# A change to a kernel

A Trainium2 kernel in Tile. Each change is traced through the code before it is run; then its result is given, and at the end why.

## The inputs

From the reference program:

~~~python
D_MODEL = 1024
BATCH = 1
SEQ = 1024
DEPTH = 1
N_MIXERS = 2
EPS = 1e-6
N_MEM = 256
MEM_HEADS = 4
MEM_HEAD_DIM = 64
MEM_WIDTH = MEM_HEADS * MEM_HEAD_DIM
MIX_WIDTH = D_MODEL - MEM_WIDTH
ML_HEADS = 4
ML_V_DIM = MIX_WIDTH // ML_HEADS
ML_QK_DIM = ML_V_DIM // 2
ML_CONV = 4
ML_CHUNK = 128
ML_IN_WIDTH = 2 * ML_HEADS * ML_QK_DIM + 2 * MIX_WIDTH + 2 * ML_HEADS + MEM_WIDTH
MLA_HEADS = 12
MLA_NOPE = 64
MLA_ROPE = 32
MLA_V = MIX_WIDTH // MLA_HEADS
MLA_Q_RANK = 384
MLA_KV_RANK = 256
MLA_IN_WIDTH = MLA_Q_RANK + MLA_KV_RANK + MLA_ROPE + MEM_WIDTH
ROPE_THETA = 10000.0
Q_BLOCK = 128
D_FF = 4 * D_MODEL
kernel_name = 'hybrid_mlstm_mla_memory_trunk'
F32 = jnp.float32
_drawn_inputs = setup_inputs
def setup_inputs(seed: int = 0) -> dict:
    key = jax.random.key(seed)
    ks = jax.random.split(key, 32)
    def dense(k, fi, fo):
        return jax.random.normal(k, (fi, fo), F32) * (fi ** -0.5)
    def gain(k, *shape):
        return 1.0 + 0.02 * jax.random.normal(k, shape, F32)
    x = jax.random.normal(ks[0], (BATCH, SEQ, D_MODEL), F32)
    mem = jax.random.normal(ks[1], (BATCH, N_MEM, D_MODEL), F32)
    positions = (jax.random.randint(ks[2], (BATCH, 1), 0, 1024, dtype=jnp.int32)
                 + jnp.arange(SEQ, dtype=jnp.int32)[None, :])
    return {
        'x': x,
        'mem': mem,
        'positions': positions,
        'mem_norm': gain(ks[3], D_MODEL),
        'w_mem_kv': dense(ks[4], D_MODEL, 2 * MEM_WIDTH),
        'norm_mix0': gain(ks[5], D_MODEL),
        'w_in0': dense(ks[6], D_MODEL, ML_IN_WIDTH),
        'b_igate0': 0.1 * jax.random.normal(ks[7], (ML_HEADS,), F32),
        'b_fgate0': jnp.linspace(3.0, 6.0, ML_HEADS, dtype=F32) + 0.1 * jax.random.normal(ks[8], (ML_HEADS,), F32),
        'w_conv0': jax.random.normal(ks[9], (ML_CONV, 2 * ML_HEADS * ML_QK_DIM), F32) * (ML_CONV ** -0.5),
        'w_hnorm0': gain(ks[10], ML_HEADS, ML_V_DIM),
        'w_out0': dense(ks[11], D_MODEL, D_MODEL),
        'norm_ffn0': gain(ks[12], D_MODEL),
        'w_ff1_0': dense(ks[13], D_MODEL, D_FF),
        'w_ff2_0': dense(ks[14], D_FF, D_MODEL),
        'norm_mix1': gain(ks[15], D_MODEL),
        'w_in1': dense(ks[16], D_MODEL, MLA_IN_WIDTH),
        'w_qnorm1': gain(ks[17], MLA_Q_RANK),
        'w_uq1': dense(ks[18], MLA_Q_RANK, MLA_HEADS * (MLA_NOPE + MLA_ROPE)),
        'w_kvnorm1': gain(ks[19], MLA_KV_RANK),
        'w_ukv1': dense(ks[20], MLA_KV_RANK, MLA_HEADS * (MLA_NOPE + MLA_V)),
        'w_out1': dense(ks[21], D_MODEL, D_MODEL),
        'norm_ffn1': gain(ks[22], D_MODEL),
        'w_ff1_1': dense(ks[23], D_MODEL, D_FF),
        'w_ff2_1': dense(ks[24], D_FF, D_MODEL),
        'final_norm': gain(ks[25], D_MODEL),
    }
def setup_inputs(seed=0):
    import zlib
    import numpy as np
    out = dict(_drawn_inputs(seed))
    spreads = {}
    factors = {'mem_norm': 8.0,
     'norm_mix0': 3.179,
     'b_igate0': 64.0,
     'w_hnorm0': 64.284,
     'norm_ffn0': 11.645,
     'final_norm': 22.371}
    for name, (base, spread) in spreads.items():
        noise = np.random.default_rng([zlib.crc32(name.encode()), seed]).standard_normal(out[name].shape)
        drawn = base * np.exp(spread * noise) if base else spread * noise
        out[name] = __import__('jax').numpy.asarray(drawn.astype(out[name].dtype))
    for name, factor in factors.items():
        out[name] = (out[name] * factor).astype(out[name].dtype)
    return out
~~~

## The kernel

This version passes the check below. Parts that the changes do not touch are left out, as marked.

~~~python
from contextlib import ExitStack
import concourse.bass as bass
import concourse.tile as tile
from concourse import mybir
from concourse.masks import make_identity
from concourse._compat import with_exitstack
F32 = mybir.dt.float32
F32R = mybir.dt.float32r
AF = mybir.ActivationFunctionType
ALU = mybir.AluOpType
AX = mybir.AxisListType
P = 128
D = 1024
KB = D // P
S = 1024
HT = 512
TPH = HT // P
NMEM = 256
H = 4
DK = 96
DV = 192
VA = DV + 2
VCOL = 2 * DV + 4
DFF = 4096
NPAIR = DFF // (2 * P)
NCH = NPAIR // 2
EPS = 1e-6
SQK = 0.25 * DK ** -0.5
SMEM = 64 ** -0.5
@with_exitstack
def trunk_kernel(ctx, tc, a, out):
    nc = tc.nc
    V, A, G, T = nc.vector, nc.scalar, nc.gpsimd, nc.tensor
    const = ctx.enter_context(tc.tile_pool(name="const", bufs=1))
    wpool = ctx.enter_context(tc.tile_pool(name="w", bufs=1))
    qkx = ctx.enter_context(tc.tile_pool(name="qkx", bufs=2))
    cm = ctx.enter_context(tc.tile_pool(name="cm", bufs=2))
    psum = ctx.enter_context(tc.tile_pool(name="ps", bufs=8, space=bass.MemoryType.PSUM))
    dram = ctx.enter_context(tc.tile_pool(name="dr", bufs=2, space=bass.MemoryType.DRAM))
    def ps(name):
        return psum.tile([P, 512], F32, tag="ps", name=name)
    small = const.tile([P, 4 * KB + 32], F32, name="small")
    nc.scalar.dma_start(small[:, :4 * KB + 24], a["cols"])
    ones = const.tile([P, P], F32, name="ones")
    V.memset(ones, 1.0)
    spare = const.tile([P, 1], F32, name="spare")
    A.activation(spare, ones[:, :1], AF.Tanh)
    warm = ps("warm")
    for _ in range(8):
        T.matmul(warm[:, :P], lhsT=ones, rhs=ones, start=True, stop=True)
    ident = const.tile([P, P], F32, name="ident")
    make_identity(nc, ident)
    tri = const.tile([P, P], F32, name="tri")
    G.affine_select(tri, ones, pattern=[[1, P]], compare_op=ALU.is_ge, fill=0.0,
                    base=0, channel_multiplier=-1)
    last = cm.tile([P, P], F32, name="last", bufs=1)
    G.affine_select(last, ones, pattern=[[0, P]], compare_op=ALU.is_ge, fill=0.0,
                    base=-(P - 1), channel_multiplier=1)
    ones_r = cm.tile([P, P], F32R, name="ones_r", bufs=1)
    V.tensor_copy(ones_r, ones)
    mhalf = const.tile([P, 16], F32, name="mhalf")
# ... lines 62 to 64 left out
    gbias = const.tile([P, 2 * H], F32, name="gbias")
    xa = const.tile([P, 2, KB, HT], F32R, name="xa")
    queue = []
    def first_part_of(dst, src):
        if queue:
            with tc.issue_after(queue.pop()):
                i = A.activation(dst, src, AF.Copy)
            queue.append(i.ins)
        else:
            A.activation(dst, src, AF.Copy)
    def load_w(src, n, name, pool=None, engine=G):
        raw = wpool.tile([P, 512], F32, tag="raw", name=f"r_{name}", bufs=4)
        nc.sync.dma_start(raw[:, :n], src)
        if pool:
            w = pool.tile([P, 2, 2, 512], F32R, tag="hb", name=f"w_{name}", bufs=10)
            w = w[:, :, 0]
        else:
            w = wpool.tile([P, 2, 512], F32R, tag="w", name=f"w_{name}", bufs=5)
# ... lines 83 to 86 left out
        return w
    def mm3(out, lh, ll, rh, rl, start, stop, goes_on=False, keep=lambda i: None):
        keep(T.matmul(out, lhsT=lh, rhs=rh, start=start, stop=False, skip_group_check=goes_on))
        keep(T.matmul(out, lhsT=lh, rhs=rl, start=False, stop=False, skip_group_check=goes_on))
        keep(T.matmul(out, lhsT=ll, rhs=rh, start=False, stop=stop, skip_group_check=goes_on))
    def split(hi, lo, src):
        A.activation(hi, src, AF.Copy)
        V.tensor_tensor(lo, src, hi, ALU.subtract)
    def split_scaled(hi, lo, src, col):
        A.activation(hi, src, AF.Copy, scale=col)
        V.scalar_tensor_tensor(lo, src, col, hi, ALU.mult, ALU.subtract)
    def add_square(acc, src, first, nm):
        n = src.shape[-1]
        if first:
            A.activation(acc[:, :n], src, AF.Square)
        else:
            sq = cm.tile([P, HT], F32, tag="tmp", name=f"sq_{nm}")
            A.activation(sq[:, :n], src, AF.Square)
            V.tensor_tensor(acc[:, :n], acc[:, :n], sq[:, :n], ALU.add)
    def rms(acc, n, nm, parts=None):
# ... lines 107 to 114 left out
        t = cm.tile([P, HT], F32, tag="tmp", name=f"rt_{nm}")
        V.transpose(t[:, :n], p[:, :n])
        c = cm.tile([P, 2, 16], F32, tag="rms_c", name=f"rc_{nm}")
# ... lines 118 to 120 left out
        r = cm.tile([P, HT], F32, tag="rms_r", name=f"rr_{nm}")
        V.transpose(r[:, :n], c[:, 1, :nb].unsqueeze(2).broadcast_to([P, nb, 32]))
        return r, c[:, 1, :]
    def fast_rms(sums, n, nm):
# ... lines 125 to 128 left out
        t = cm.tile([P, HT], F32, tag="tmp", name=f"rt_{nm}")
        V.transpose(t[:, :n], p[:, :n])
        c = cm.tile([P, 88], F32, tag="rms_o", name=f"rc_{nm}")[:, :48].rearrange("p (i b) -> p i b", i=3)
# ... lines 132 to 138 left out
        r = cm.tile([P, HT], F32, tag="rms_r", name=f"rr_{nm}")
        V.transpose(r[:, :n], y.unsqueeze(2).broadcast_to([P, nb, 32]))
        return r
    def rms_cols(c, n, nm):
        nt = n // P
        r = cm.tile([P, TPH], F32, tag="rms_k", name=f"rk_{nm}")
        cv = c[:, :4 * nt].rearrange("p (t q) -> p t q", q=4)
        for q in range(4):
            V.tensor_copy(r[32 * q:32 * q + 32, :nt], cv[32 * q:32 * q + 32, :, q])
        return r
    x1d = dram.tile([2, P, KB, HT], F32, tag="x1d", name="x1d", bufs=1)
    hd = dram.tile([NPAIR, P, 7, HT], F32, tag="hd", name="hd", bufs=1)
    later = []
    def wait(n):
        for _ in range(n):
            yield
    def run(dense, side=(), every=1, finish=True):
        side = iter(side)
        for i, _ in enumerate(dense):
            if i % every == every - 1:
                next(side, None)
            if later:
                later.pop(0)()
        if finish:
            for _ in side:
                pass
    def seq(*gens):
        for g in gens:
            yield from g
    att = ExitStack()
    mem = att.enter_context(tc.tile_pool(name="mem", bufs=1))
    at = att.enter_context(tc.tile_pool(name="at", bufs=1))
    kbd = mem.tile([P, 2, 2, 2 * NMEM], F32R, name="kbd")
    vmem = mem.tile([P, 2, 2, 2, 3, 64], F32R, name="vmem")
    halo = at.tile([P, 6, 3], F32, name="halo")
    whn = at.tile([P, H * DV], F32, name="whn")
    st = {}
    def load_x(h, k):
        raw = wpool.tile([P, HT], F32, tag="xr", name=f"x{h}{k}", bufs=2)
        nc.sync.dma_start(raw, a["xT"][h, :, k])
        if h == 0 and k < 2:
            col = g_mix[:, k:k + 1]
            V.tensor_scalar(xa[:, 0, k], raw, col, None, ALU.mult)
            V.scalar_tensor_tensor(xa[:, 1, k], raw, col, xa[:, 0, k], ALU.mult, ALU.subtract)
        else:
            split_scaled(xa[:, 0, k], xa[:, 1, k], raw, g_mix[:, k:k + 1])
        return raw
    def conv(h, b, qk):
        d = b + b // 3
        raw = qk[:, d]
        acc = at.tile([P, HT], F32, tag="cacc", name=f"ca{h}{b}", bufs=2)
        A.activation(acc, raw, AF.Copy, scale=taps[:, b, 3:4])
# ... lines 191 to 198 left out
        th = cm.tile([P, HT], F32, tag="tmp", name=f"ct{h}{b}")
# ... lines 200 to 203 left out
    def project_qk(h):
        qk = qkx.tile([P, 8, HT], F32, tag="qk", name=f"qk{h}")
        st["qk", h] = qk
        acc = cm.tile([P, HT], F32, tag="acc", name=f"acc{h}")
# ... lines 208 to 232 left out
    def project_v(h):
        gi = at.tile([P, H, TPH], F32, tag="gi", name=f"gi{h}")
        gf = at.tile([P, H, TPH], F32, tag="gf", name=f"gf{h}")
        vs = []
        for t in range(TPH):
            v = at.tile([P, H, VA], F32, tag="v", name=f"v{h}{t}", bufs=4)
# ... lines 239 to 259 left out
    def project_o(h, nxt=None):
        gs = [at.tile([P, H, DV], F32, tag="g", name=f"g{h}{t}", bufs=4) for t in range(TPH)]
        st["g", h] = gs
        after = []
        hr = at.tile([P, TPH], F32, tag="hr", name=f"hr{h}", bufs=2)
# ... lines 265 to 287 left out
    def project_qmem(h):
        qm = mem.tile([P, 2, 2, HT], F32R, tag="qm", name=f"qm{h}")
        st["qm", h] = qm
        for b in range(2):
# ... lines 292 to 300 left out
            t = at.tile([P, HT], F32, tag="cacc", name=f"qmt{h}{b}", bufs=2)
# ... lines 302 to 304 left out
    def memory_load():
        xm = qkx.tile([P, KB, 2, NMEM], F32R, tag="qk", name="xm")
        acc = cm.tile([P, HT], F32, tag="acc", name="accm")
        for k in range(KB):
            raw = wpool.tile([P, HT], F32, tag="xr", name=f"xm{k}", bufs=2)
            nc.sync.dma_start(raw[:, :NMEM], a["memT"][:, k])
            split_scaled(xm[:, k, 0], xm[:, k, 1], raw[:, :NMEM], g_mem[:, k:k + 1])
            add_square(acc, raw[:, :NMEM], k == 0, f"m{k}")
            yield
        st["xm"] = xm, acc
    def memory_kv():
        xm, acc = st["xm"]
        zero = at.tile([P, HT], F32, tag="cacc", name="zero", bufs=2)
# ... lines 318 to 332 left out
        for b, p in enumerate(pk):
            t = at.tile([P, HT], F32, tag="cacc", name=f"mkt{b}", bufs=2)
# ... lines 335 to 357 left out
        for t in range(2):
            s = at.tile([P, HT], F32, tag="cacc", name=f"mvt{t}", bufs=2)
            V.tensor_scalar(s[:, :NMEM], pv[t][:, :NMEM], rk[:, t:t + 1], None, ALU.mult)
            s = s[:, :NMEM].rearrange("p (b e d) -> p b e d", b=2, e=2)
            for b in range(2):
                split(vmem[:, t, 0, b, 0::2], vmem[:, t, 1, b, 0::2], s[:, b])
        yield
    def gates(h):
        n = H * TPH
        fl = lambda t: t.rearrange("p h c -> p (h c)")
        nt = lambda nm, bufs=1: at.tile([P, n], F32, tag=nm, name=f"{nm}{h}", bufs=bufs)
        f, ii = fl(st["gf", h]), fl(st["gi", h])
        e, u, l, a_c = nt("ge"), nt("gu"), nt("gl"), nt("ga", 2)
        bp, end = (at.tile([P, 2 * n], F32, tag=nm, name=f"{nm}{h}") for nm in ("gbp", "gend"))
        b_s, pnat, bend, pmax = bp[:, :n], bp[:, n:], end[:, :n], end[:, n:]
        V.scalar_tensor_tensor(e, f, -1.0, f, ALU.mult, ALU.max)
        A.activation(e, e, AF.Exp, scale=-1.0)
        V.tensor_scalar(u, e, 1.0, None, ALU.add)
        A.activation(l, u, AF.Ln)
        V.scalar_tensor_tensor(u, u, -1.0, e, ALU.add, ALU.subtract)
        V.tensor_tensor(l, l, u, ALU.subtract)
        V.scalar_tensor_tensor(l, f, 0.0, l, ALU.min, ALU.subtract)
        yield from wait(3)
        p = ps(f"gb{h}")
        T.matmul(p[:, 0:n], lhsT=tri, rhs=l, start=True, stop=True)
        V.tensor_copy(b_s, p[:, 0:n])
        V.tensor_tensor(a_c, ii, b_s, ALU.subtract)
        yield from wait(2)
        pt = ps(f"ga{h}")
        T.transpose(pt[:n, :P], in_=a_c, identity=ident)
        aT = cm.tile([P, HT], F32, tag="tmp", name=f"gaT{h}")[:n, :2 * P].rearrange("p (i j) -> p i j", i=2)
        V.tensor_copy(aT[:, 0], pt[:n, :P])
        V.tensor_tensor_scan(aT[:, 1], aT[:, 0], aT[:, 0], -3.0e38, ALU.max, ALU.max)
        pd = dram.tile([n, P], F32, tag="pd", name=f"pd{h}")
        nc.sync.dma_start(pd, aT[:, 1])
        yield
        pn = ps(f"gp{h}")
        T.transpose(pn[:, :n], in_=aT[:, 1], identity=ident[:n, :n])
        V.tensor_copy(pnat, pn[:, :n])
        yield
        T.matmul(pn[:, n:3 * n], lhsT=last, rhs=bp, start=True, stop=True)
        V.tensor_copy(end, pn[:, n:3 * n])
        mp = at.tile([P, H, TPH + 1], F32, tag="mprev", name=f"mp{h}", bufs=2)
# ... lines 401 to 404 left out
        for i in range(H):
            V.tensor_tensor_scan(mp[:, i, 1:], pmax[:, i * TPH:(i + 1) * TPH], bend[:, i * TPH:(i + 1) * TPH],
                                 mp[:, i, 0:1], ALU.max, ALU.add)
        st["mp"] = mp
        v3 = lambda t: t.rearrange("p (h c) -> p h c", c=TPH)
        m0 = mp[:, :, :TPH]
        uu, dec, emn, mend = nt("guu", 2), nt("gdec", 2), nt("gemn", 2), nt("gme")
        V.tensor_tensor(v3(mend), m0, v3(pmax), ALU.max)
        V.tensor_tensor(uu, a_c, mend, ALU.subtract)
        A.activation(uu, uu, AF.Exp)
        V.tensor_tensor(v3(dec), m0, v3(mend), ALU.subtract)
        A.activation(dec, dec, AF.Exp)
        V.tensor_tensor(v3(emn), m0, v3(pnat), ALU.max)
        V.tensor_tensor(emn, emn, b_s, ALU.add)
        A.activation(emn, emn, AF.Exp, scale=-1.0)
        st["gt", h] = dict(a=v3(a_c), mp=mp, u=v3(uu), dec=v3(dec), emn=v3(emn), pd=pd)
        yield
    def mlstm_chunk(h, t):
        c = h * TPH + t
        tok = slice(t * P, (t + 1) * P)
        nm = f"{c}"
        qk, v, gt = st["qk", h], st["v", h][t], st["gt", h]
        m = at.tile([P, H, P], F32, tag="m", name=f"m{nm}", bufs=2)
        src = gt["pd"].rearrange("(h c) j -> c h j", c=TPH)[t]
        nc.sync.dma_start(m, src.unsqueeze(0).broadcast_to([P, H, P]))
        V.tensor_tensor(m, m, gt["mp"][:, :, t].unsqueeze(2).broadcast_to([P, H, P]), ALU.max)
        w = at.tile([P, H, P], F32, tag="wt", name=f"wt{nm}", bufs=2)
# ... lines 432 to 435 left out
        if c > 0:
            qa = m
            for i in range(H):
                A.activation(qa[:DK, i], m[:DK, i], AF.Exp, bias=gt["mp"][:DK, i, t:t + 1], scale=-1.0)
            V.scalar_tensor_tensor(qa[:DK], qk[:DK, 0:4, tok], SQK, qa[:DK], ALU.mult, ALU.mult)
        p_s = ps(f"s{nm}")
        for i in range(H):
            T.matmul(p_s[:, i * P:(i + 1) * P], lhsT=qk[:DK, 4 + i, tok], rhs=qk[:DK, i, tok], start=True, stop=True)
        V.scalar_tensor_tensor(w.rearrange("p h j -> p (h j)"), p_s, SQK, w.rearrange("p h j -> p (h j)"),
                               ALU.mult, ALU.mult)
        if c < 2 * TPH - 1:
            pk = ps(f"k{nm}")
            for i in range(H):
                T.transpose(pk[:, i * DK:(i + 1) * DK], in_=qk[:DK, 4 + i, tok], identity=ident[:DK, :DK])
            uk = at.tile([P, H, DK], F32, tag="uk", name=f"uk{nm}", bufs=2)
            V.tensor_tensor(uk, pk[:, :H * DK].rearrange("p (h d) -> p h d", d=DK),
                            gt["u"][:, :, t].unsqueeze(2).broadcast_to([P, H, DK]), ALU.mult)
        yield
        C = st.get("C")
        pn = [ps(f"n{nm}{j}") for j in range(2)]
        for i in range(H):
            o = pn[i // 2][:, (i % 2) * VA:(i % 2) * VA + DV + 1]
            T.matmul(o, lhsT=w[:, i], rhs=v[:, i, :DV + 1], start=True, stop=c == 0)
            if c > 0:
                T.matmul(o, lhsT=qa[:DK, i], rhs=C[:, i, :DV + 1], start=False, stop=True)
        if c < 2 * TPH - 1:
            pc = [ps(f"c{nm}{j}") for j in range(2)]
            C2 = at.tile([DK, H, VA], F32, tag="C", name=f"C{nm}", bufs=2)
            for i in range(H):
                o = pc[i // 2][:DK, (i % 2) * VA:(i % 2) * VA + DV + 1]
                T.matmul(o, lhsT=uk[:, i], rhs=v[:, i, :DV + 1], start=True, stop=True)
                if c == 0:
                    V.tensor_copy(C2[:, i, :DV + 1], o)
                else:
                    V.scalar_tensor_tensor(C2[:, i, :DV + 1], C[:, i, :DV + 1], gt["dec"][:DK, i, t:t + 1], o,
                                           ALU.mult, ALU.add)
            st["C"] = C2
        yield
        y, g = at.tile([P, H * DV], F32, tag="y", name=f"y{nm}", bufs=4), st["g", h][t]
        st["y", h, t] = y
        sc = at.tile([P, 5, H], F32, tag="sc", name=f"sc{nm}", bufs=2)
# ... lines 477 to 486 left out
        V.scalar_tensor_tensor(t1, ss, 1.0 / DV, t1, ALU.mult, ALU.mult)
        V.tensor_scalar(t1, t1, EPS, None, ALU.add)
        G.tensor_tensor(rs, t1, mhalf[:, :H], ALU.pow)
        V.scalar_tensor_tensor(col, rec, 0.5, rs, ALU.mult, ALU.mult)
# ... lines 491 to 493 left out
    def scores(h, t):
        c, tok, qm = h * TPH + t, slice(t * P, (t + 1) * P), st["qm", h]
        cst = at.tile([P, 3, H], F32, tag="cst", name=f"cst{c}", bufs=2)
        nmax, sm, rs = (cst[:, i] for i in range(3))
        prs = []
        for b in range(2):
            own = slice(2 * b, 2 * b + 2)
            p = ps(f"cs{c}{b}")
            mm3(p, qm[:, b, 0, tok], qm[:, b, 1, tok], kbd[:, b, 0], kbd[:, b, 1], True, True)
            pv = p.rearrange("p (e m) -> p e m", e=2)
            V.tensor_reduce(nmax[:, own], pv, AX.X, ALU.max)
            V.tensor_scalar(nmax[:, own], nmax[:, own], -SMEM, None, ALU.mult)
            pr = at.tile([P, 2, NMEM], F32, tag="pr", name=f"pr{c}{b}", bufs=2)
            for e in range(2):
# ... lines 508 to 511 left out
            for e in range(2):
                V.tensor_scalar(pr[:, e], pr[:, e], rs[:, 2 * b + e:2 * b + e + 1], None, ALU.mult)
            prs.append(pr)
        return prs
    def transposes(h, t, prs, pT):
        for b in range(2):
            pt = ps(f"ct{h * TPH + t}{b}")
            for e in range(2):
                for mb in range(2):
                    j = 2 * e + mb
                    T.transpose(pt[:, j * P:(j + 1) * P], in_=prs[b][:, e, mb * P:(mb + 1) * P], identity=ident)
            tok = slice(t % 2 * P, t % 2 * P + P)
            split(pT[:, 4 * b:4 * b + 4, 0, tok], pT[:, 4 * b:4 * b + 4, 1, tok],
                  pt.rearrange("p (j t) -> p j t", t=P))
    def values(h, t, pT):
        po = ps(f"co{h * TPH + t}")
        for b in range(2):
            o = po[:, b * 2 * P:(b + 1) * 2 * P]
            for e in range(2):
                for mb in range(2):
                    v = [vmem[:, mb, i, b].rearrange("p a d -> p (a d)")[:, 64 * e:64 * e + P] for i in range(2)]
                    j = 4 * b + 2 * e + mb
                    mm3(o, v[0], v[1], pT[:, j, 0], pT[:, j, 1], j % 4 == 0, j % 4 == 3)
        tok = slice((t - 1) * P, (t + 1) * P)
        V.tensor_copy(st["ym", h][:, :, tok], po.rearrange("p (b t) -> p b t", b=2))
    def tiles(h):
        st["ym", h] = at.tile([P, 2, HT], F32, tag="ym", name=f"ym{h}", bufs=2)
        pT = qkx.tile([P, 2 * H, 2, 2 * P], F32R, tag="qk", name=f"pT{h}")
# ... lines 540 to 549 left out
    def transpose_y(h, k):
        if k < 6:
            p = ps(f"yt{h}{k}")
            for t in range(TPH):
                T.transpose(p[:, t * P:(t + 1) * P], in_=st["y", h, t][:, k * P:(k + 1) * P], identity=ident)
        else:
            p = st["ym", h][:, k - 6]
        split(xa[:, 0, k], xa[:, 1, k], p)
    def project_out(h, nxt=None):
        acc = cm.tile([P, HT], F32, tag="acc", name=f"facc{h}")
        st["facc", h] = acc
        for b in range(KB):
            res = wpool.tile([P, HT], F32, tag="xr", name=f"res{h}{b}", bufs=2)
            nc.sync.dma_start(res, a["xT"][h, :, b])
            p = ps(f"wo{h}{b}")
            for u in range(2):
                w = load_w(a["w_out"][b, u], 512, f"wo{h}{b}{u}")
                for kk in range(4):
                    k = 4 * u + kk
                    c = slice(kk * P, (kk + 1) * P)
                    mm3(p, w[:, 0, c], w[:, 1, c], xa[:, 0, k], xa[:, 1, k], k == 0, k == KB - 1)
                if b == KB - 1 and nxt:
                    for k in range(4 * u, 4 * u + 4):
                        nxt(k)
                if u == 0:
                    yield
            if b == 0:
                x1 = st["x1", h] = qkx.tile([P, KB, HT], F32, tag="qk", name=f"x1{h}")
            V.tensor_tensor(x1[:, b], p, res, ALU.add)
            if h and b == KB - 1:
                sq = st["last_sq"] = cm.tile([P, HT], F32, tag="tmp", name="sq_last")
                st["squared"] = A.activation(sq, x1[:, b], AF.Square).ins
            else:
                add_square(acc, x1[:, b], b == 0, f"f{h}{b}")
            if b % 2:
                nc.sync.dma_start(x1d[h, :, b - 1:b + 1], x1[:, b - 1:b + 1])
            yield
    chunks = lambda h: seq(*(mlstm_chunk(h, t) for t in range(TPH)))
    run(project_qk(0))
    nc.sync.dma_start(gbias, a["gbias"].partition_broadcast(P))
    nc.sync.dma_start(whn, a["whn"].partition_broadcast(P))
    run(project_v(0), memory_load())
    run(seq(memory_kv(), project_qmem(0)), seq(wait(4), gates(0)))
# ... lines 593 to 597 left out
    att.close()
    fp = ctx.enter_context(tc.tile_pool(name="ff", bufs=1))
    def right_tile(nm):
        return fp.tile([P, 2, 2, HT], F32R, tag="hb", name=nm, bufs=10)
    B11, B21, B22, T1, T2 = ([right_tile(f"{nm}_{k}") for k in range(2)] for nm in ("B11", "B21", "B22", "T1", "T2"))
    T3, T4 = ([xa[:, :, k:k + 2] for k in (b, b + 2)] for b in (0, 4))
    gain = lambda b: g_ffn[:, b:b + 1]
    ORDER = ("1", "2", "6", "5", "7", "4", "3")
    BEGUN = 6
    def w_parts(pool, srcs, nm, homes=None, on=None, both=None, on_v="36"):
        raw = {}
        def load(key):
            tag, bufs = ("xr", 2) if key == "22" else ("raw", 4)
            r = wpool.tile([P, 512], F32, tag=tag, name=f"r_{nm}{key}", bufs=bufs)
            nc.sync.dma_start(r, srcs[key])
            raw[key] = r
        if both is not None:
            r = pool.tile([P, 2, 512], F32, tag="hraw", name=f"r_{nm}", bufs=2)
            nc.sync.dma_start(r, both.rearrange("i p c -> p i c"))
            raw["11"], raw["21"] = r[:, 0], r[:, 1]
        for key in srcs:
            if key in raw:
                continue
            if not homes:
                load(key)
            elif key in homes:
                raw[key] = homes[key]
                nc.sync.dma_start(raw[key], srcs[key])
        sums, made = {}, {}
        def comb(key, x, y, op):
            t = pool.tile([P, 512], F32, tag="sum", name=f"{key}_{nm}", bufs=3)
            i = (on or G).tensor_tensor(t, x, y, op)
            if on:
                tc.keep_in_program_order(i)
            sums[key] = t
            return t
        def add_up():
            comb("S1", raw["21"], raw["22"], ALU.add)
            comb("S2", sums["S1"], raw["11"], ALU.subtract)
        if homes:
            add_up()
            comb("S3", raw["11"], raw["21"], ALU.subtract)
        def get(i):
            if i not in made:
                made[i] = make(i, on or lows)
            return made[i]
        lows = None
        def again(*keys):
            nonlocal lows
            lows = V
            for key in keys:
                load(key)
        get.again = again
        def make(i, lows):
            if i == "1":
                src = raw["11"]
            elif i == "2":
                src = raw["12"]
            elif i == "6":
                if "S2" not in sums:
                    add_up()
                src = sums["S2"]
            elif i == "5":
                src = sums["S1"]
            elif i == "7":
                src = sums.get("S3") or comb("S3", raw["11"], raw["21"], ALU.subtract)
            elif i == "4":
                src = raw["22"]
            else:
                src = comb("S4", raw["12"], sums["S2"], ALU.subtract)
            w = wpool.tile([P, 2, 512], F32R, tag="w", name=f"w{i}_{nm}", bufs=5)
            first_part_of(w[:, 0], src)
            engine = lows or (V if i in on_v else G)
            low = engine.tensor_tensor(w[:, 1], src, w[:, 0], ALU.subtract)
            if lows:
                tc.keep_in_program_order(low)
            return w
        return get
    def pair_parts(p, homes=None, on=None):
        return w_parts(fp, {f"{i + 1}{j + 1}": a["w_ff1"][2 * p + i, j] for i in range(2) for j in range(2)},
                       f"a{p}", homes, on, a["w_ff1"][2 * p:2 * p + 2, 0] if p > 1 else None,
                       "3645" if p < BEGUN else "36")
    x0, dense = st["x1", 0], project_out(1)
    hraw = [fp.tile([P, 2, HT], F32, tag="hraw", name=f"hs_{i}", bufs=2) for i in range(2)]
    for i, _ in enumerate(dense):
        if i == 4:
            r = rms(st["facc", 0], HT, "f0", [T2[0][:, i, 0] for i in range(2)])[0]
            tc.keep_in_program_order(A.preload_act_table_set("natural_log_exp_and_others"))
        if i >= 6 and i < 14:
            b = i - 6
            V.scalar_tensor_tensor(x0[:, b], x0[:, b], gain(b), r, ALU.mult, ALU.mult)
            t = (B11 if b < 4 else B21)[b % 4 // 2][:, :, b % 2]
            split(t[:, 0], t[:, 1], x0[:, b])
        if i == 8:
            a0 = pair_parts(0, {"21": hraw[1][:, 0], "22": hraw[1][:, 1], "11": hraw[0][:, 1]})
            a0.again()
    x1_ = st["x1", 1]
    def other_half():
        r = fast_rms([(ones, st["facc", 1]), (ones, st["last_sq"])], HT, "f1")
        keep = tc.keep_in_program_order
        def high(dst, b, src):
            A.activation(dst[b // 2][:, 0, b % 2], src, AF.Copy)
        def low(dst, b, src):
            keep(V.tensor_tensor(dst[b // 2][:, 1, b % 2], src, dst[b // 2][:, 0, b % 2], ALU.subtract))
        def norm(k):
            keep(V.scalar_tensor_tensor(x1_[:, k], x1_[:, k], gain(k), r, ALU.mult, ALU.mult))
        def t1(b):
            keep(V.tensor_tensor(x0[:, b], x1_[:, b], x0[:, b], ALU.subtract))
            high(T1, b, x0[:, b])
        norm(0)
# ... lines 708 to 712 left out
        for b in range(4):
# ... lines 714 to 717 left out
            yield
            keep(V.tensor_tensor(x0[:, b], x1_[:, b + 4], x0[:, b], ALU.subtract))
            high(T2, b, x0[:, b])
            yield
# ... lines 722 to 728 left out
        for b in range(4):
            keep(V.tensor_tensor(x1_[:, b], x1_[:, b + 4], x1_[:, b], ALU.subtract))
            high(T3, b, x1_[:, b])
            yield
# ... lines 733 to 737 left out
        for b in range(4):
            keep(V.tensor_tensor(x0[:, b + 4], x0[:, b + 4], x0[:, b], ALU.subtract))
            high(T4, b, x0[:, b + 4])
            high(B22, b, x1_[:, b + 4])
            yield
            if b:
                low(T4, b - 1, x0[:, b + 3])
                yield
        low(T4, 3, x0[:, 7])
        yield
        for b in range(4):
            low(B22, b, x1_[:, b + 4])
            yield
    right = {"1": B11, "2": B21, "6": T2, "5": T1, "7": T3, "4": T4, "3": B22}
    SLOT = {i: n for n, i in enumerate(ORDER)}
    def product1(bank, w, i, start):
        r = right[i]
        for k in range(4):
            c = slice(k * P, (k + 1) * P)
            mm3(bank, w[:, 0, c], w[:, 1, c], r[k // 2][:, 0, k % 2], r[k // 2][:, 1, k % 2],
                start and k == 0, k == 3, not start, tc.keep_in_program_order)
    def relu_square(dst, src):
        A.activation(dst, src, AF.Relu)
        A.activation(dst, dst, AF.Square)
    class Pair:
        pass
    def early():
        pairs = [Pair() for _ in range(BEGUN)]
        units, steps = {}, None
        def unit(u):
            if u < 2 * BEGUN:
                units[u] = load_w(a["w_ff1"][u // 2 * 2, u % 2], 512, f"e{u}", engine=G if u < 5 else V)
            elif u - 2 * BEGUN < 3:
                a0("657"[u - 2 * BEGUN])
        def sum_up(o):
            tc.keep_in_program_order(V.tensor_tensor(o.s0, o.s0, o.Y, ALU.add))
        for u in range(3):
            unit(u)
        queue.append(st["squared"])
        for u in range(3, 5):
            unit(u)
        for j in range(2 * BEGUN):
            o = pairs[j // 2]
            if j % 2 == 0:
                o.p, o.X = j // 2, ps(f"fX{j // 2}")
                product1(o.X, units.pop(j), "1", True)
                if o.p:
                    tag = ("acc", "acc", "tmp", "tmp", "rms_r")[o.p - 1]
                    o.s0 = cm.tile([P, HT], F32, tag=tag, name=f"hs{o.p}")
                else:
                    o.s0 = hraw[0][:, 0]
                A.activation(o.s0, o.X, AF.Copy)
            else:
                o.Y = ps(f"fY{o.p}")
                if j == 1:
                    steps = other_half()
                    next(steps)
                    with tc.issue_after(st["sum_end"]):
                        product1(o.Y, units.pop(j), "2", True)
                else:
                    product1(o.Y, units.pop(j), "2", True)
            n = 4
            if j:
                unit(j + 4)
                n -= 1
            if j >= 2 and j % 2 == 0:
                sum_up(pairs[j // 2 - 1])
                n -= 1
            if j >= 2:
                for _ in range(n):
                    next(steps, None)
        return pairs, steps, sum_up
    def first_part(p):
        o = begun.get(p) or Pair()
        o.w = pair_parts(p, on=V if p == 1 else None) if p else a0
        if p not in begun:
            o.p, o.X, o.Y, o.Z = p, ps(f"fX{p}"), None, None
            product1(o.X, o.w("1"), "1", True)
        if p > 1:
            o.h = qkx.tile([P, 7, HT], F32, tag="qk", name=f"hq{p}")
            o.s = [o.h[:, SLOT[i]] for i in "173"]
        elif p:
            o.s = [None, hraw[1][:, 1], cm.tile([P, HT], F32, tag="rms_r", name="hs_1")]
        else:
            o.s = [None, hraw[0][:, 1], hraw[1][:, 0]]
        if p in begun:
            o.s[0] = o.s0
        else:
            A.activation(o.s[0], o.X, AF.Copy)
        return o
    def second_part(o):
        if o.p not in begun:
            o.Y = ps(f"fY{o.p}")
            product1(o.Y, o.w("2"), "2", True)
            V.tensor_tensor(o.s[0], o.s[0], o.Y, ALU.add)
            relu_square(o.s[0], o.s[0])
    def third_part(o):
        product1(o.X, o.w("6"), "6", False)
        A.activation(o.s[1], o.X, AF.Copy)
    def product5(o):
        o.Z = ps(f"fZ{o.p}")
        product1(o.Z, o.w("5"), "5", True)
    def product7(o):
        product1(o.X, o.w("7"), "7", False)
        A.activation(o.s[2], o.X, AF.Copy)
    def sixth_part(o):
        if o.p < 2:
            o.h = qkx.tile([P, 7, HT], F32, tag="qk", name=f"hq{o.p}")
        else:
            product7(o)
        h22 = o.h[:, SLOT["3"]]
        V.tensor_tensor(h22, o.s[2], o.Z, ALU.add)
        if o.p in begun:
            relu_square(o.h[:, SLOT["1"]], o.s[0])
        relu_square(h22, h22)
    def fourth_part(o):
        product1(o.X, o.w("4"), "4", False)
        h21 = o.h[:, SLOT["2"]]
        relu_square(h21, o.X)
    def fifth_part(o):
        product1(o.Z, o.w("3"), "3", False)
        h12 = o.h[:, SLOT["7"]]
        V.tensor_tensor(h12, o.s[1], o.Z, ALU.add)
        relu_square(h12, h12)
        if o.p < NPAIR - 2:
            h11, h21, t2, t1, _, t4, h22 = (o.h[:, n] for n in range(7))
            V.tensor_tensor(t1, h12, h11, ALU.subtract)
            V.tensor_tensor(h12, h22, h12, ALU.subtract)
            V.tensor_tensor(t2, h22, t1, ALU.subtract)
            V.tensor_tensor(t4, h21, t2, ALU.subtract)
            nc.sync.dma_start(hd[o.p], o.h)
        else:
            for n in (0, 1, 4, 6):
                nc.sync.dma_start(hd[o.p, :, n], o.h[:, n])
    begun, steps, sum_up = early()
    begun, old = {o.p: o for o in begun}, None
    def go_on(n):
        for _ in range(n):
            next(steps, None)
    for p in range(NPAIR):
        cur = first_part(p)
        if p == 0:
            cur.w.again("12", "22")
            third_part(cur)
            sum_up(begun[BEGUN - 1])
            go_on(4)
            product5(cur)
            go_on(2)
            product7(cur)
        elif p == 1:
            third_part(cur)
            go_on(1)
            product5(cur)
            go_on(3)
            product7(cur)
            go_on(4)
            sixth_part(old)
            fourth_part(old)
            go_on(4)
            sixth_part(cur)
            fifth_part(old)
        elif p in begun:
            third_part(cur)
            fourth_part(old)
            product5(cur)
            fifth_part(old)
            sixth_part(cur)
        else:
            fourth_part(old)
            second_part(cur)
            fifth_part(old)
            third_part(cur)
            product5(cur)
            sixth_part(cur)
        old = cur
    x1 = []
    def load_x1(h):
        x1.append(qkx.tile([P, KB, HT], F32, tag="qk", name=f"xo{h}"))
        for b in range(0, KB, 4):
            nc.sync.dma_start(x1[h][:, b:b + 2], x1d[h, :, b:b + 2])
        for b in range(2, KB, 4):
            nc.sync.dma_start(x1[h][:, b:b + 2], x1d[h, :, b:b + 2])
    def right_parts(c, n):
        raw = fp.tile([P, 2, HT], F32, tag="hraw", name=f"hr{c}{n}", bufs=2)
        nc.sync.dma_start(raw, hd[2 * c:2 * c + 2, :, n].rearrange("q p t -> p q t"))
        t = right_tile(f"hb{c}{n}")
        split(t[:, 0], t[:, 1], raw)
        return t
    def product2(banks, w, r, start):
        for e in range(2):
            for k in range(2):
                c = slice((2 * e + k) * P, (2 * e + k + 1) * P)
                mm3(banks[e], w[:, 0, c], w[:, 1, c], r[:, 0, k], r[:, 1, k], start and k == 0, k == 1, not start)
    def add_out(i, h, o, banks):
        for e in range(2):
            x = x1[h][:, 4 * i + o.ob + e]
            V.tensor_tensor(x, x, banks[e], ALU.add)
    def two(nm, o):
        return [ps(f"{nm}{o.c}{o.ob}{e}") for e in range(2)]
    def quarter_first(c, q, rights):
        o = Pair()
        o.c, o.ob, o.r = c, 2 * q, rights
        o.w = w_parts(fp, {f"{i + 1}{j + 1}": a["w_ff2"][c, q, i, j] for i in range(2) for j in range(2)}, f"b{c}{q}")
        o.X = two("gX", o)
        if "1" not in rights:
            rights["1"] = right_parts(c, SLOT["1"])
        product2(o.X, o.w("1"), rights["1"], True)
        add_out(0, 0, o, o.X)
        return o
    def step(o, i):
        if i not in o.r:
            o.r[i] = right_parts(o.c, SLOT[i])
        if i == "2":
            o.Y = two("gY", o)
            product2(o.Y, o.w(i), o.r[i], True)
            add_out(0, 0, o, o.Y)
        elif i == "6":
            product2(o.X, o.w(i), o.r[i], False)
            add_out(0, 1, o, o.X)
        elif i == "5":
            o.Z = two("gZ", o)
            product2(o.Z, o.w(i), o.r[i], True)
            add_out(1, 1, o, o.Z)
        elif i == "7":
            product2(o.X, o.w(i), o.r[i], False)
            add_out(1, 1, o, o.X)
        elif i == "4":
            product2(o.X, o.w(i), o.r[i], False)
            add_out(1, 0, o, o.X)
        else:
            product2(o.Z, o.w(i), o.r[i], False)
            add_out(0, 1, o, o.Z)
    last_pair, old = old, None
    queue.clear()
    for c in range(NCH - 1):
        rights = {}
        for q in range(2):
            if c == 0 and q == 0:
                rights["1"] = right_parts(c, SLOT["1"])
                load_x1(0)
            cur = quarter_first(c, q, rights)
            if c == 0 and q == 0:
                fourth_part(last_pair)
                rights["2"] = right_parts(c, SLOT["2"])
                fifth_part(last_pair)
                load_x1(1)
            if old:
                step(old, "4")
            step(cur, "2")
            if old:
                step(old, "3")
            for i in ("6", "5", "7"):
                step(cur, i)
            old = cur
    step(old, "4")
    step(old, "3")
    def last_chunk():
        c = NCH - 1
        hs = {(j, h): right_parts(c, n) for (j, h), n in
              {(0, 0): 0, (1, 0): 1, (0, 1): 4, (1, 1): 6}.items()}
        ws, waiting, outs, late = {}, None, [], []
        for h, t0, n in ((0, 0, HT), (1, 0, HT // 2), (1, HT // 2, HT // 2)):
            tok = slice(t0, t0 + n)
            acc = cm.tile([P, HT], F32, tag="acc", name=f"oacc{h}{t0}")
            for b in range(KB):
                i, q, e = b // 4, b // 2 % 2, b % 2
                if t0 == 0 and e == 0:
                    for j in range(2):
                        ws[b, j] = load_w(a["w_ff2"][c, q, i, j], 512, f"f2{b}{j}{h}",
                                          fp if h and b > 3 else None)
                p = ps(f"f2{b}{h}{t0}")
                for j in range(2):
                    w = ws[b - e, j]
                    for k in range(2):
                        cc = slice((2 * e + k) * P, (2 * e + k + 1) * P)
                        mm3(p[:, :n], w[:, 0, cc], w[:, 1, cc], hs[j, h][:, 0, k, tok], hs[j, h][:, 1, k, tok],
                            j == 0 and k == 0, j == 1 and k == 1)
                x = x1[h][:, b, tok]
                V.tensor_tensor(x, x, p[:, :n], ALU.add)
                if b < KB - 2 or t0 == 0:
                    add_square(acc, x, b == 0, f"o{h}{t0}{b}")
                else:
                    sq = fp.tile([P, HT], F32, tag="sum", name=f"sq_o{h}{t0}{b}", bufs=3)
                    A.activation(sq[:, :n], x, AF.Square)
                    late.append(sq)
                if waiting and b == 3:
                    outs.append(finish(*waiting))
            while outs:
                outs.pop()()
            if not late:
                late = fp.tile([P, 2, 2, HT], F32R, tag="hb", name=f"sum_o{h}{t0}", bufs=10)[:, 0]
# ... lines 1029 to 1033 left out
        finish(*waiting)()
    def finish(h, t0, n, sums):
        tok = slice(t0, t0 + n)
        r = fast_rms(sums, n, f"o{h}{t0}")
        on_pool = {(0, 0): range(KB), (1, 0): (0, 1, 3, 4, 5, 7), (1, HT // 2): (3, 7)}[h, t0]
        def write():
            for b in range(KB):
                o = x1[h][:, b, tok]
                A.activation(o, o, AF.Copy, scale=g_fin[:, b:b + 1])
                (G if b in on_pool else V).tensor_tensor(o, o, r[:, :n], ALU.mult)
                if b % 2:
                    nc.sync.dma_start(out[h, :, b - 1:b + 1, tok], x1[h][:, b - 1:b + 1, tok])
        return write
    last_chunk()
def _lay_out(i):
    import numpy as np
    c = np.ascontiguousarray
    def halves(xT, n):
        return c(xT.reshape(KB, P, -1, n).transpose(2, 1, 0, 3))
    def blocks(w):
        n = w.shape[1] // P
        return c(w.reshape(2, 4, P, n, P).transpose(3, 0, 2, 1, 4).reshape(n, 2, P, 512))
    def cols(v):
        return v.reshape(KB, P).T
# ... lines 1058 to 1072 left out
    return {
# ... lines 1074 to 1085 left out
        "w_out": blocks(i["w_out0"]),
        "w_ff1": blocks(i["w_ff1_0"]),
        "w_ff2": c(i["w_ff2_0"].reshape(NCH, 2, 2, P, 2, 2, 2, P).transpose(0, 5, 4, 2, 3, 6, 1, 7)
                   .reshape(NCH, 2, 2, 2, P, 512)),
    }
def kernel(**inputs):
# ... lines 1092 to 1098 left out
    aps = {k: nc.dram_tensor(k, v.shape, mybir.dt.from_np(v.dtype), kind="ExternalInput").ap()
           for k, v in arrays.items()}
    out = nc.dram_tensor("out", (2, P, KB, HT), F32, kind="ExternalOutput").ap()
    with tile.TileContext(nc, schedule_with_timeline_sim=True) as tc:
        trunk_kernel(tc, aps, out)
    r = run_bass_kernel_spmd(nc, [arrays], core_ids=[0])
# ... lines 1105 to 1107 left out
~~~

## The check

Each version is built for the chip and then run in the instruction-level simulator with its race detector on. The run must end, and the outputs must be finite and agree with the reference within bounds. A version can fail by a data race, a semaphore race, a deadlock, NaN or inf, wrong values, a read of memory that it has not written, or a refusal by the build. The simulator fills memory that was never written with NaN and refuses most reads of bytes that still belong to an earlier tile. Tile gives a tile its slot at its first write; tiles of one tag take their slots in the order in which the code first writes them, while other ready work may be reordered; a deadlock over slots is found when the kernel is built.

## Change 1, to the kernel above

~~~diff
--- before.py
+++ after.py
@@ -604,6 +604,7 @@
     gain = lambda b: g_ffn[:, b:b + 1]
     ORDER = ("1", "2", "6", "5", "7", "4", "3")
     BEGUN = 6
+    ROW = [0, 1, 6, 2, 7, 3, 8, 4, 9, 5, *range(10, NPAIR)]
     def w_parts(pool, srcs, nm, homes=None, on=None, both=None, on_v="36"):
         raw = {}
         def load(key):
@@ -675,7 +676,7 @@
         return get
     def pair_parts(p, homes=None, on=None):
         return w_parts(fp, {f"{i + 1}{j + 1}": a["w_ff1"][2 * p + i, j] for i in range(2) for j in range(2)},
-                       f"a{p}", homes, on, a["w_ff1"][2 * p:2 * p + 2, 0] if p > 1 else None,
+                       f"a{p}", homes, on, a["w_ff1"][2 * p:2 * p + 2, 0] if p not in ROW[:3] else None,
                        "3645" if p < BEGUN else "36")
     x0, dense = st["x1", 0], project_out(1)
     hraw = [fp.tile([P, 2, HT], F32, tag="hraw", name=f"hs_{i}", bufs=2) for i in range(2)]
@@ -750,12 +751,15 @@
             yield
     right = {"1": B11, "2": B21, "6": T2, "5": T1, "7": T3, "4": T4, "3": B22}
     SLOT = {i: n for n, i in enumerate(ORDER)}
+    def keep_order(i):
+        tc.keep_in_program_order(i)
+        st["last_product"] = i.ins
     def product1(bank, w, i, start):
         r = right[i]
         for k in range(4):
             c = slice(k * P, (k + 1) * P)
             mm3(bank, w[:, 0, c], w[:, 1, c], r[k // 2][:, 0, k % 2], r[k // 2][:, 1, k % 2],
-                start and k == 0, k == 3, not start, tc.keep_in_program_order)
+                start and k == 0, k == 3, not start, keep_order)
     def relu_square(dst, src):
         A.activation(dst, src, AF.Relu)
         A.activation(dst, dst, AF.Square)
@@ -813,26 +817,34 @@
         if p not in begun:
             o.p, o.X, o.Y, o.Z = p, ps(f"fX{p}"), None, None
             product1(o.X, o.w("1"), "1", True)
-        if p > 1:
-            o.h = qkx.tile([P, 7, HT], F32, tag="qk", name=f"hq{p}")
-            o.s = [o.h[:, SLOT[i]] for i in "173"]
-        elif p:
+        if p == 0:
+            o.s = [None, hraw[0][:, 1], hraw[1][:, 0]]
+        elif p == 1:
             o.s = [None, hraw[1][:, 1], cm.tile([P, HT], F32, tag="rms_r", name="hs_1")]
-        else:
-            o.s = [None, hraw[0][:, 1], hraw[1][:, 0]]
+        elif p == ROW[2]:
+            o.s = [hraw[0][:, 0], None, None]
+        else:
+            home(o)
         if p in begun:
             o.s[0] = o.s0
         else:
             A.activation(o.s[0], o.X, AF.Copy)
         return o
+    def home(o):
+        o.h = qkx.tile([P, 7, HT], F32, tag="qk", name=f"hq{o.p}")
+        o.s = [o.h[:, SLOT[i]] for i in "173"]
     def second_part(o):
-        if o.p not in begun:
-            o.Y = ps(f"fY{o.p}")
-            product1(o.Y, o.w("2"), "2", True)
-            V.tensor_tensor(o.s[0], o.s[0], o.Y, ALU.add)
+        o.Y = ps(f"fY{o.p}")
+        product1(o.Y, o.w("2"), "2", True)
+        V.tensor_tensor(o.s[0], o.s[0], o.Y, ALU.add)
+        if o.p != ROW[2]:
             relu_square(o.s[0], o.s[0])
     def third_part(o):
         product1(o.X, o.w("6"), "6", False)
+        if o.p == ROW[2]:
+            s0 = o.s[0]
+            home(o)
+            relu_square(o.s[0], s0)
         A.activation(o.s[1], o.X, AF.Copy)
     def product5(o):
         o.Z = ps(f"fZ{o.p}")
@@ -850,14 +862,17 @@
         if o.p in begun:
             relu_square(o.h[:, SLOT["1"]], o.s[0])
         relu_square(h22, h22)
+        for n in (0, 6):
+            nc.sync.dma_start(hd[o.p, :, n], o.h[:, n])
     def fourth_part(o):
         product1(o.X, o.w("4"), "4", False)
         h21 = o.h[:, SLOT["2"]]
         relu_square(h21, o.X)
+        nc.sync.dma_start(hd[o.p, :, 1], o.h[:, 1])
     def fifth_part(o):
         product1(o.Z, o.w("3"), "3", False)
         h12 = o.h[:, SLOT["7"]]
-        V.tensor_tensor(h12, o.s[1], o.Z, ALU.add)
+        st["h12"] = V.tensor_tensor(h12, o.s[1], o.Z, ALU.add).ins
         relu_square(h12, h12)
         if o.p < NPAIR - 2:
             h11, h21, t2, t1, _, t4, h22 = (o.h[:, n] for n in range(7))
@@ -865,16 +880,15 @@
             V.tensor_tensor(h12, h22, h12, ALU.subtract)
             V.tensor_tensor(t2, h22, t1, ALU.subtract)
             V.tensor_tensor(t4, h21, t2, ALU.subtract)
-            nc.sync.dma_start(hd[o.p], o.h)
-        else:
-            for n in (0, 1, 4, 6):
-                nc.sync.dma_start(hd[o.p, :, n], o.h[:, n])
+            nc.sync.dma_start(hd[o.p, :, 2:6], o.h[:, 2:6])
+        else:
+            nc.sync.dma_start(hd[o.p, :, 4], o.h[:, 4])
     begun, steps, sum_up = early()
     begun, old = {o.p: o for o in begun}, None
     def go_on(n):
         for _ in range(n):
             next(steps, None)
-    for p in range(NPAIR):
+    for p in ROW:
         cur = first_part(p)
         if p == 0:
             cur.w.again("12", "22")
@@ -893,16 +907,18 @@
             go_on(4)
             sixth_part(old)
             fourth_part(old)
-            go_on(4)
-            sixth_part(cur)
-            fifth_part(old)
+            first = old
         elif p in begun:
             third_part(cur)
             fourth_part(old)
+            fifth_part(old)
             product5(cur)
-            fifth_part(old)
             sixth_part(cur)
         else:
+            if p == ROW[2]:
+                go_on(4)
+                sixth_part(old)
+                fifth_part(first)
             fourth_part(old)
             second_part(cur)
             fifth_part(old)
@@ -942,7 +958,6 @@
         if "1" not in rights:
             rights["1"] = right_parts(c, SLOT["1"])
         product2(o.X, o.w("1"), rights["1"], True)
-        add_out(0, 0, o, o.X)
         return o
     def step(o, i):
         if i not in o.r:
@@ -978,12 +993,19 @@
             cur = quarter_first(c, q, rights)
             if c == 0 and q == 0:
                 fourth_part(last_pair)
-                rights["2"] = right_parts(c, SLOT["2"])
                 fifth_part(last_pair)
                 load_x1(1)
+                rights["2"] = right_parts(c, SLOT["2"])
+                with tc.issue_after(st["h12"]):
+                    add_out(0, 0, cur, cur.X)
+                with tc.issue_after(st["last_product"]):
+                    step(cur, "2")
+            else:
+                add_out(0, 0, cur, cur.X)
             if old:
                 step(old, "4")
-            step(cur, "2")
+            if c or q:
+                step(cur, "2")
             if old:
                 step(old, "3")
             for i in ("6", "5", "7"):
~~~

### Trace

1. The diff, in order.
   - `ROW` reorders the pairs to 0, 1, 6, 2, 7, 3, 8, 4, 9, 5, 10..15.
   - `pair_parts` drops the joint `hraw` load for p in {0, 1, 6}; pair 6 then loads 11, 12, 21 under tag `raw` (4) and 22 under `xr` (2).
   - `keep_order` wraps `keep_in_program_order` and records the last matmul.
   - `first_part`: pair 6 puts `s[0]` in `hraw[0][:, 0]`; `home` takes the `qk` tile.
   - `second_part` loses its `begun` test and skips the squaring for pair 6; `third_part` does `home` and the squaring for pair 6.
   - `sixth_part`, `fourth_part` and `fifth_part` store `hd` in pieces: slots 0 and 6, then 1, then 2:6 (or 4).
   - The main loop moves `go_on(4)`, `sixth_part(1)` and `fifth_part(0)` into pair 6's trip, and moves `fifth_part(old)` ahead of `product5(cur)`.
   - The first quarter's `add_out`, `rights["2"]` and step "2" are reordered under `issue_after`.

2. Coverage. NPAIR = 4096/256 = 16. `ROW` has 10 leading entries, 0..9 each once, then 10..15. Pairs 6..9 are not in `begun` and take the `else` branch; 2..5 take `elif p in begun`. `first` is set at p = 1 and read at p = 6. `second_part` is called only in `else`, so dropping its test changes nothing. The last pair is still 15, as `last_pair` needs.

3. Does pair 6 overwrite live data in `hraw[0][:, 0]`? That half held pair 0's `s0`. Its last read is `relu_square(o.h[:, SLOT["1"]], o.s[0])` in `sixth_part(0)`, in p = 1's trip. The copy from X6 comes in p = 6's `first_part`. Pair 0's `s[1]` is the other half and is read in `fifth_part(0)`. Tile tracks the write after read, so the order is safe.

4. `hraw` slots. `r_a2` is the first new tile, at `first_part(2)`. By then `hs_0` has had its last read (`relu_square(o.s[0], s0)` in `third_part(6)`) and `hs_1` its own (`fifth_part(1)`, in p = 6's trip). Had pair 6 taken a joint tile, both halves would have been held; `p not in ROW[:3]` avoids that.

5. `raw` slots at p = 6. Held before it: 12 of pair 0 (for S4), then 11, 12 and 21 of pair 1. S2 and S3 of pair 1 have freed 11 and 21. So 11_6 and 12_6 get slots, while 21_6 must wait for 12 of pair 0, freed by `S4_a0` in `fifth_part(0)`, later in the code. Can that close a cycle? `S4_a0` runs on GpSimd and needs raw 12, S2 and a `sum` slot.
   - The three `sum` slots hold S2_0, S2_1 and S3_1; S3_1 is free once pair 1's weight 7 is made, which is earlier.
   - The only reader of 21_6 is S1_6 (and S3_6), from `third_part(6)` on.
   - On the sync queue 21_6 may hold back 22_6 and the stores of pairs 0 and 1; `S4_a0` depends on none of them.
   - On GpSimd the low of weight 1 of pair 6 needs 11_6, which has a slot.

   No instruction that `S4_a0` waits for is behind 21_6, so it comes out as a delay only.

6. `xr` has two slots: 22_0 ends at `fourth_part(0)`, so 22_6 replaces it while 22_1 lives. 22_2 follows `fourth_part(1)`, 22_7 follows `fourth_part(6)` in p = 2's trip, and 22_3 follows `fourth_part(2)` in p = 7's.

7. `qk` slots (2). `hq0` is written in `sixth_part(0)`, `hq1` in `sixth_part(1)` after the moved `go_on(4)`; the x tiles end there as before. `fifth_part(0)` stores `hq0`, then `third_part(6)` writes `hq6` in its place. `fifth_part(1)` has come before that, so `hq2` finds a slot. For `hq7`, `fifth_part(6)` is already in p = 2's trip; this is what moving it before `product5` leaves intact. Then `hq3` follows `fifth_part(2)`. At most two are alive at each point.

8. PSUM, 8 banks. After `early`: X0..X5. Pair 0 adds Z0 after Y5 is summed, 7; pair 1 adds Z1, 8. `fourth_part(0)` frees X0, 7. X6 makes 8. `fifth_part(0)` frees Z0 and `fourth_part(1)` frees X1, leaving 6; Y6 makes 7. `fifth_part(1)` frees Z1, then Z6 comes in with X2..X6. Later trips hold fewer. At the end X15, Z15, two X and two Y are 6. It fits.

9. Operands of the moved products. Product "3" reads B22, whose lows are the last steps. `go_on(4)` still precedes `fifth_part(first)`, so `low(B22, ...)` is traced before the read. Pair 6's earlier product "1" reads B11, complete since the `dense` loop. The unseen lines of `other_half` are not moved against each other. The `rms_r` tile of pair 1 lives a little longer; no new tile of that tag comes between.

10. Do the piecewise stores send final values? Slot 0 is final after `relu_square` in `sixth_part` (0..5), `second_part` (7 and up) or `third_part` (6). Slot 6 is squared just before its store. Slot 1 is stored after its own squaring. `fifth_part` writes slots 3, 4, 2 and 5, and only reads 0, 1 and 6, so 2:6 carries everything else. Pairs 14 and 15 store 0, 6, 1 and 4, which `last_chunk` reads as (0, 1, 4, 6). The DRAM tile `hd` orders loads after stores through Tile. The Trainium skill says that DMAs on the same queue are not ordered; semaphores from these tracked dependencies do that here, and the pieces are disjoint.

11. Pair 6's arithmetic. `s[0]` is X, then X + Y in `second_part`, unsquared; `s0 = o.s[0]` is saved before `home` replaces the list, and `relu_square(o.s[0], s0)` writes slot 0. `s[1]` is copied after product 6 into the new tile, and `product7` in `sixth_part` uses the new `s[2]`. The values are unchanged.

12. The first quarter of the second product. `add_out(0, 0, cur, cur.X)` still comes before step "6" accumulates into X, and `x1[0]` was loaded before. `issue_after(st["h12"])` takes a VectorE instruction of `fifth_part(15)`, and `st["last_product"]` its last matmul; both precede the block in program order, so the edges point forward. `queue.clear()` came earlier, so `first_part_of` nests no other edge. Tile `xo1` waits for the stores of `hq15`, all traced before; `rights["2"]` is loaded after it and before step "2". For other quarters the `else` and `if c or q` give each add and step once. The skipped step "4" at the first trip agrees with `old = None`.

13. Weighing: no fault was followed to a failure. The riskiest new access is the load of 21_6, whose slot is released only by a later line. `comb("S4", raw["12"], sums["S2"], ALU.subtract)` for pair 0 closes it, since that does not depend on the load. Next is the reuse of `hraw[0][:, 0]`, closed by `sixth_part(0)`. The forecast is a pass, with a slot deadlock in the build as the main remaining doubt.

Verdict before the run: it passes the check (chance of passing: 86 in 100).

### Result

The version deadlocked.

~~~text
DeadlockException: Deadlock detected!
Tile r_a812_5331 (needed by I-5332, InstDMACopy from kernel.py::613) is waiting for a slot of tag 'raw' of pool 'w' (bufs=4); all of that tag's slots are held by r_a212_4964, r_a312_5220, r_a612_4780, r_a712_5075.
Tile r_a3_5218 (needed by I-5219, InstDMACopy from kernel.py::617) is waiting for a slot of tag 'hraw' of pool 'ff' (bufs=2); all of that tag's slots are held by r_a2_4962, r_a7_5073.
Tile S4_a6_5007 (needed by I-5008, InstTensorTensor from kernel.py::630) is waiting for a slot of tag 'sum' of pool 'ff' (bufs=3); all of that tag's slots are held by S1_a2_4969, S2_a2_4971, S2_a6_4902.
Tile r_a322_5222 (needed by I-5223, InstDMACopy from kernel.py::613) is waiting for a slot of tag 'xr' of pool 'w' (bufs=2); all of that tag's slots are held by r_a222_4966, r_a722_5077.
If the tiles on a line above must be live at the same time, raise bufs= for their tag or give some of them another tag.
  line 1124, in kernel: with tile.TileContext(nc, schedule_with_timeline_sim=True) as tc:
~~~

## Trying a fix

The third line of the message is the root: `S4_a6` waits for a `sum` slot while `S1_a2`, `S2_a2` and `S2_a6` hold all three. In pair 2's trip `third_part(cur)` makes `S1_a2` and `S2_a2`; `S2_a6` is kept for `S4_a6`, made in `fifth_part(old)`. The last reader of `S1_a2` is weight 5 of pair 2, made in `product5(cur)`, which the change put behind `fifth_part(old)`. That weight cannot overtake: its `w` tile comes after weight 3 of pair 6, whose source is `S4_a6`. The `raw`, `hraw` and `xr` lines only follow from this stall. Trips 3, 4 and 5 share the slip and the lines. A repair can free `S1` of the current pair before `S4` of the old one, without a fourth `sum` slot, whose space is not shown. Putting `product5(cur)` first does so.

~~~diff
--- before.py
+++ after.py
@@ -912,6 +912,6 @@
             third_part(cur)
             fourth_part(old)
+            product5(cur)
             fifth_part(old)
-            product5(cur)
             sixth_part(cur)
         else:
~~~

Weight 5 of pair 2 frees `S1_a2`, so `S4_a6` gets its slot beside `S2_a2` and `S2_a6`; `S3_a2` then replaces `S4_a6` or `S2_a6`. The new order adds Z2 to X2..X5 and Z6, after X6 is freed: six PSUM banks. `fifth_part(6)` still precedes `hq7`. The `raw`, `hraw` and `xr` counts then clear in turn. What remains is a hidden fault in the reordered first quarter or in unprinted lines. Chance of passing: 88 in 100.

The patched version passed the check.

The run confirms that putting `product5(cur)` back first ends the deadlock; with one hunk in it, the pass is that hunk's own. It was not run on a chip. The patch cures the fault for the check and leaves the program's values alone. It gives up one part of the change, `fifth_part(old)` ahead of `product5(cur)` in trips 2 to 5. The `else` branch needs no mending: there `fifth_part(old)` already precedes `third_part(cur)`.

## Why change 1 failed

A slot is released only after its tile's last reader, and tiles of one tag are first written in code order; the first rule shows in the message and the code, the second is stated under the check. `tc.issue_after(queue.pop())` also chains the weights' first copies in code order. Before the change, `product5(cur)` stood before `fifth_part(old)`, so S1 of the current pair was released before S4 of the old one was needed.

On a chip. The build stops while the instructions are being ordered, so no program exists and nothing reaches a chip.

The trace in hindsight. Step 5 counted the `sum` slots only for pair 0: "The three `sum` slots hold S2_0, S2_1 and S3_1". That count was not repeated at p = 2, the first trip where `fifth_part(old)` had moved ahead of `product5(cur)`. Steps 6 to 8 followed the reordered branch for `xr`, `qk` and PSUM, and step 9 took the operands, but none recounted `sum`.

Step 13 took `S4_a0` as the deciding case. Walking `third_part(2)`, `fourth_part(6)`, `fifth_part(6)` against `sums`, with the chain in `first_part_of`, would have shown the cycle.

To carry over. When a change swaps two calls that make and consume slot-limited tiles, recount every tag those calls touch, helper tags included, on the first trip in the new order, and ask whether each holder's last reader now sits behind the waiting tile.
